# A change to a kernel

A Trainium2 kernel in raw Bass. Each change is traced through the code before it is run; then its result is given, and at the end why.

## The inputs

From the reference program:

~~~python
D_MODEL = 1024
BATCH = 1
SEQ = 1024
DEPTH = 1
DEC_BATCH = 1
DEC_SEQ = 32
PAST_LEN = 512
CHUNK = 64
D_PLE = 256
D_MIX = D_MODEL
D_A = D_MIX // 4
H_A = 4
GMLP_CHUNK = 128
D_B = D_MIX // 4
CONV_W = 3
D_C = D_MIX // 2
H_C = 4
DV_C = D_C // H_C
DK_C = DV_C // 2
GATE_RANK = 16
GATE_TAU = 16.0
D_FF = 2816
EPS = 1e-6
SPLIT_SIZES = (D_A, D_A, D_B, D_B, D_B, H_C * DK_C, H_C * DK_C, D_C, D_C, GATE_RANK)
P_TOT = sum(SPLIT_SIZES)
SPLIT_IDX = tuple(int(s) for s in np.cumsum(SPLIT_SIZES)[:-1])
kernel_name = "hybrid_streaming_gmlp_conv_gla_step"
_drawn_inputs = setup_inputs
def setup_inputs(seed: int = 0) -> dict:
    key = jax.random.key(seed)
    ks = jax.random.split(key, 32)
    def nrm(k, shape, scale=1.0):
        return jax.random.normal(k, shape, jnp.float32) * scale
    def gain(k, shape):
        return 1.0 + 0.05 * jax.random.normal(k, shape, jnp.float32)
    return {
        "x_prompt": nrm(ks[0], (BATCH, SEQ, D_MODEL)),
        "x_sample": nrm(ks[1], (DEC_BATCH, DEC_SEQ, D_MODEL)),
        "p_prompt": nrm(ks[2], (DEPTH, BATCH, SEQ, D_PLE)),
        "p_sample": nrm(ks[3], (DEPTH, DEC_BATCH, DEC_SEQ, D_PLE)),
        "state_conv": nrm(ks[4], (DEPTH, DEC_BATCH, CONV_W - 1, D_B)),
        "state_gla": nrm(ks[5], (DEPTH, DEC_BATCH, H_C, DK_C, DV_C), 0.5),
        "norm_ffn1": gain(ks[6], (DEPTH, D_MODEL)),
        "w_ffn1_gate": nrm(ks[7], (DEPTH, D_MODEL, D_FF), D_MODEL ** -0.5),
        "w_ffn1_up": nrm(ks[8], (DEPTH, D_MODEL, D_FF), D_MODEL ** -0.5),
        "w_ffn1_down": nrm(ks[9], (DEPTH, D_FF, D_MODEL), D_FF ** -0.5),
        "norm_mix": gain(ks[10], (DEPTH, D_MODEL)),
        "w_in": nrm(ks[11], (DEPTH, D_MODEL, P_TOT), D_MODEL ** -0.5),
        "w_s": nrm(ks[12], (DEPTH, H_A, GMLP_CHUNK, GMLP_CHUNK), GMLP_CHUNK ** -0.5),
        "b_s": 1.0 + 0.01 * jax.random.normal(ks[13], (DEPTH, H_A, GMLP_CHUNK), jnp.float32),
        "conv_w": nrm(ks[14], (DEPTH, CONV_W, D_B), CONV_W ** -0.5),
        "w_gate2": nrm(ks[15], (DEPTH, GATE_RANK, H_C * DK_C), GATE_RANK ** -0.5),
        "b_gate2": nrm(ks[16], (DEPTH, H_C * DK_C), 0.1),
        "gla_norm": gain(ks[17], (DEPTH, D_C)),
        "w_o": nrm(ks[18], (DEPTH, D_MIX, D_MODEL), D_MIX ** -0.5),
        "norm_ffn2": gain(ks[19], (DEPTH, D_MODEL)),
        "w_ffn2_gate": nrm(ks[20], (DEPTH, D_MODEL, D_FF), D_MODEL ** -0.5),
        "w_ffn2_up": nrm(ks[21], (DEPTH, D_MODEL, D_FF), D_MODEL ** -0.5),
        "w_ffn2_down": nrm(ks[22], (DEPTH, D_FF, D_MODEL), D_FF ** -0.5),
        "norm_ple": gain(ks[23], (DEPTH, D_MODEL)),
        "w_ple_gate": nrm(ks[24], (DEPTH, D_MODEL, D_MODEL), D_MODEL ** -0.5),
        "w_ple_proj": nrm(ks[25], (DEPTH, D_PLE, D_MODEL), D_PLE ** -0.5),
        "final_norm": gain(ks[26], (D_MODEL,)),
    }
def setup_inputs(seed=0):
    import zlib
    import numpy as np
    out = dict(_drawn_inputs(seed))
    spreads = {}
    factors = {'b_s': 8.0, 'gla_norm': 3.966, 'norm_ffn2': 3.879, 'norm_ple': 8.0}
    for name, (base, spread) in spreads.items():
        noise = np.random.default_rng([zlib.crc32(name.encode()), seed]).standard_normal(out[name].shape)
        drawn = base * np.exp(spread * noise) if base else spread * noise
        out[name] = __import__('jax').numpy.asarray(drawn.astype(out[name].dtype))
    for name, factor in factors.items():
        out[name] = (out[name] * factor).astype(out[name].dtype)
    return out
~~~

## The kernel

This version passes the check below. Parts that the changes do not touch are left out, as marked.

~~~python
from contextlib import ExitStack
import concourse.bass as bass
from concourse import mybir
P = 128
F32 = mybir.dt.float32
F32R = mybir.dt.float32r
ALU = mybir.AluOpType
ACT = mybir.ActivationFunctionType
def hybrid_trunk(nc, a, o):
    (y_prompt, y_sample, conv_prompt, gla_prompt, conv_sample, gla_sample, v_sample) = o
    depth, batch, seq, d_ple = a["p_prompt"].shape
    _, dec_batch, dec, d = a["x_sample"].shape[0:1] + a["x_sample"].shape[0:1] + a["x_sample"].shape[1:]
    assert depth == 1 and batch == 1 and dec_batch == 1
    ff = a["w_ffn1_gate"].shape[2]
    T = seq + dec
    KT = d // P
    FT = ff // P
    NB = 3
    TB = T // NB
    assert TB * NB == T and TB <= 512 and FT % 2 == 0
    NTILE = seq // P
    heads, dk, dv = a["state_gla"].shape[2:]
    L = 64
    NPAIR = heads // 2
# ... lines 25 to 47 left out
    SET_A, SET_B = 0, 1
# ... lines 49 to 61 left out
    u_va = [take_unit(g) for g in g_va]
# ... lines 63 to 67 left out
    g_r = g_big[NTILE:] + [take((SET_B, SET_A)[i % 2]) for i in range(3)]
    u_r = u_big[NTILE:] + [take_unit(g) for g in g_r[1:]]
    g_wo = [take((SET_A, SET_B)[j % 2]) for j in range(KT)]
    u_wo = [take_unit(g) for g in g_wo]
# ... lines 72 to 98 left out
    def drained(u, n, i=0):
        f, local = u // UNITS, u % UNITS
        if local < UP_UNITS:
            return DRAINS * f + 4 * local + n - 2 + 8 * i
        return DRAINS * f + 4 * UP_UNITS + NPROD * (local - UP_UNITS) + n - 2
# ... lines 104 to 108 left out
    for n, (idx, only) in enumerate(order):
# ... lines 110 to 126 left out
    with ctx:
        base = (nc.sbuf_base + 63) // 64 * 64
        top = [base]
        def at(name, shape, dt=F32, offset=None):
            n = 4
            for s in shape[1:]:
                n *= s
            if offset is None:
                offset = top[0]
                top[0] += (n + 31) // 32 * 32
            return nc.alloc_sbuf_tensor_at(name, shape, dt, offset=offset)
        ident = at("ident", [P, P])
        ones = at("ones", [P, P])
        rows = at("rows", [P, P])
# ... lines 141 to 148 stand in the diff
        late = x
        SLOT = 2 * KP * HT * 4
        OPS = top[0]
        STAGE = OPS + NPROD * SLOT
        RING = STAGE + 4 * KT * P * 4
# ... lines 154 to 159 left out
        HOLE = SLOT // 2 - HT * 4
# ... lines 161 to 182 left out
        mix = at("mix", [P, 12, T], F32, OPS + 4 * SLOT)
        K_, KE, V_, VA, Q_ = 0, 2, 4, 8, 10
# ... lines 185 to 187 left out
        ke_n = at("ke_n", [P, 2, 2 * P])
        v_n = at("v_n", [P, D_C])
        a_t = at("a_t", [P, heads, P])
        va_n = at("va_n", [P, d_a])
        ws_t = at("ws_t", [P, heads, P])
        bias = at("bias", [P, NPAIR, P])
# ... lines 194 to 201 left out
        osq = at("osq", [P, T])
        assert top[0] <= SPARE
        reset = osq
        sum_of = {1: at("acc1", [P, T], F32, OPS + 4 * SLOT + HOLE), 2: r,
# ... lines 206 to 228 left out
        gl_parts = at("gl_parts", [P, T], F32R, offset=st_a.manual_sbuf_range[0])[0:GL_ROWS]
        w2_parts = at("w2_parts", [P, 2 * P], F32R, offset=v_n.manual_sbuf_range[0])[0:GL_ROWS]
        ws_in = st_q
        flat = mix[:].rearrange("p a b -> p (a b)")
# ... lines 233 to 240 stand in the diff
        x_half = nc.dram_tensor("x_half", [P, KT // 2, T], F32).ap()
        hop = nc.dram_tensor("h_ops", [PAIRS, P, NPROD, HT], F32).ap()
        def sem(name):
            return ctx.enter_context(nc.semaphore(name))
# ... lines 245 to 251 left out
        dve_rd = sem("dve_rd")
# ... lines 253 to 264 left out
        hop_out = sem("hop_out")
# ... lines 266 to 271 stand in the diff
        full = [sem("full_a"), sem("full_b")]
# ... lines 273 to 283 left out
        x_sq = sem("x_sq")
        xh_used = sem("xh_used")
        xg_hi = sem("xg_hi")
# ... lines 287 to 293 stand in the diff
        r_set = sem("r_set")
# ... lines 295 to 341 left out
        yb_set = sem("yb_set")
# ... lines 343 to 352 stand in the diff
        y_hi = sem("y_hi")
# ... lines 354 to 357 left out
        p_lo = sem("p_lo")
# ... lines 359 to 424 left out
        r_sample = ps[:, SETS[SET_A], TB:TB + dec]
        r_sample_ffn = ps[:, 4, TB:TB + dec]
        def r_banks(norm):
            return 0 if norm == 0 else 6
# ... lines 429 to 435 stand in the diff
            return xin_a[:, t, :] if t < X_LOW else xin_b[:, t - X_LOW, :]
# ... lines 437 to 444 stand in the diff
            return (xh if norm == 1 else xh3)[:, j, :]
        def xl_of(norm, j):
            return xl[:, j, :] if norm == 1 else xl3[j // KP][:, j % KP, :]
        def sq_of(norm, j):
            return {1: sq1[j % 2], 2: sq2, 3: sq3[j % 2]}[norm]
        def y_out(t):
            return wpst[:, t % 2, :] if t % 4 < 2 else wst[t % 2][:].rearrange("p a b -> p (a b)")
# ... lines 452 to 459 stand in the diff
            if t == NTILE:
                return ps[:, b, 0:KT * dec].rearrange("p (j n) -> p j n", n=dec)
# ... lines 462 to 505 left out
        def _(sp):
# ... lines 507 to 597 left out
            for i, c in enumerate(tiles):
                load(u_va[0] + i, column_tile(a["w_in"], slice(c * P, c * P + P)))
                if i == 1:
# ... lines 601 to 607 stand in the diff
                    for h in range(heads):
                        sp.dma_start(bias[64 * (h % 2):64 * (h % 2) + 64, h // 2, :],
# ... lines 610 to 622 left out
            sp.dma_start(v_sample[0, 0], va_n[0:dec, :]).then_inc(state_out, 16)
            sp.wait_ge(z_set, 2)
            with nc.allow_non_contiguous_dma("two columns of z a stream, 1024 numbers in all"):
                for c in range(2):
                    for dst, end in ((conv_prompt, seq + 2), (conv_sample, ZW)):
                        sp.dma_start(dst[0, 0][:, c * P:c * P + P].rearrange("w p -> p w"),
                                     zp[:, c, end - 2:end]).then_inc(state_out, 16)
# ... lines 630 to 636 stand in the diff
# ... lines 637 to 671 left out
        def _(pool):
# ... lines 673 to 678 left out
            def w_sums(u, i=0):
                npair = pairs_of(u)
                m = slice(0, npair)
                first = u % UNITS == 0
# ... lines 683 to 712 left out
            pool.memset(ones[:], 1.0).then_inc(ones_set, 1)
            pool.memset(eps[:], EPS).then_inc(ones_set, 1)
            pool.memset(ident[:], 0.0).then_inc(ones_set, 1)
            pool.wait_ge(ones_set, 3)
# ... lines 717 to 723 stand in the diff
# ... lines 724 to 735 left out
            pool.memset(ke_n[:], 0.0).then_inc(zeroed, 1)
# ... lines 737 to 763 left out
            for c in range(2):
                pool.memset(zp[:, c, 0:2], 0.0)
                first = row_of["state_conv"] + c
# ... lines 767 to 800 left out
        def _(act):
# ... lines 802 to 813 left out
            def x_square(t):
                w = P if t < NTILE else dec
                act.wait_ge(x_in[t], 16)
                if t > 0:
                    act.wait_ge(x_sq, t)
                act.activation(x_scratch[0:w], x_tokens(t), ACT.Square, accum_out=ss[0:w, t:t + 1]).then_inc(x_sq, 1)
# ... lines 820 to 823 left out
            def x_hi(norm, j):
                act.activation(xh_of(norm, j), x[:, j, :], ACT.Copy, scale=gain(norm, j)).then_inc(xg_hi, 1)
            def square(norm, j):
                before = (KT - 1) * (norm - 1)
                if norm != 2 and j > 2:
# ... lines 829 to 852 stand in the diff
# ... lines 853 to 860 left out
                act.activation(wr_hi[idx][:, 0:npair], src, ACT.Copy).then_inc(wop_hi, 1)
            def x_part_hi(f, idx, m):
                k, t = {0: (1, 1), 1: (2, 1), 5: (2, 2), 7: (1, 2)}[idx]
                act.activation(x_op_hi(f, idx)[:, m, :], x_block(k, t, m), ACT.Copy,
                               scale=gain(2 * f, 2 * m + k - 1)).then_inc(xop_hi, 1)
            def y12(f, m, idx):
                act.activation(x_op_raw(f, idx)[:, m, :], x_block(1, 2, m), ACT.Copy,
                               scale=gain(2 * f, 2 * m)).then_inc(y12_set, 1)
            def t1_hi(f, m, n):
                act.wait_ge(t1_raw, n)
                act.activation(x_op_hi(f, 3)[:, m, :], x_op_raw(f, 3)[:, m, :], ACT.Copy,
                               scale=gain(2 * f, 2 * m)).then_inc(xop_hi, 1)
# ... lines 873 to 945 left out
            def down(f, w):
# ... lines 947 to 949 left out
                for idx in (0, 1, 3, 2, 4, 5, 6):
# ... lines 951 to 963 left out
                    if before == NQ - 1:
# ... lines 965 to 983 left out
                        elif idx == 6:
                            act.wait_ge(dve_rd, drained(u, 7))
                            x_hi(norm, KT - 1)
                            square(norm, KT - 1)
            def ffn_rest(f):
# ... lines 989 to 995 left out
                for w in range(DOWN_UNITS):
# ... lines 997 to 1003 stand in the diff
# ... lines 1004 to 1013 left out
            def first_hi(n):
                act.wait_ge(w0_landed[n // 2], 16)
                act.activation(wr_hi[FIRST_RING[n]][:], w_block(0, *FIRST_LEFT[n]), ACT.Copy).then_inc(wop_hi, 1)
# ... lines 1017 to 1050 left out
            act.wait_ge(x_sq, NTILE + 1)
# ... lines 1052 to 1057 left out
            act.wait_ge(t1_raw, 1)
# ... lines 1059 to 1071 stand in the diff
            first_sum(1, 3, hq[:, 5, :])
            w_op_hi(2, 0)
            w_op_hi(2, 1)
            for n, q in enumerate((0, 2, 1, 3)):
# ... lines 1076 to 1079 left out
            w_op_hi(2, 4)
# ... lines 1081 to 1089 stand in the diff
            act.activation(gl_parts, gl, ACT.Copy).then_inc(gl_set, 1)
            split_hi(u_qkv[0])
            for c in range(NPAIR):
                s, use = g_z[c]
                act.wait_ge(full[s], use + 1)
                act.activation(mix[:, KE + c, :].rearrange("p (b n) -> p b n", b=NB), banks(s), ACT.Abs,
                               bias=cols[:, row_of["b_gate2"] + c:row_of["b_gate2"] + c + 1]
                               ).then_inc(z_abs, 1)
                act.wait_ge(z_abs, c + 1)
                act.activation(mix[:, KE + c, :], mix[:, KE + c, :], ACT.Exp, scale=-1.0).then_inc(z_exp, 1)
# ... lines 1100 to 1114 left out
            def mixers(p, e, w=P):
                t = 2 * p + e
                first = isinstance(t, int) and t == 0
# ... lines 1118 to 1130 left out
                act.activation(wh[n % 2][:], wst[n % 2][:], ACT.Copy).then_inc(w_hi, 1)
# ... lines 1132 to 1134 left out
                act.activation(v_n[0:w, :], ps[0:w, 3, :], ACT.Copy).then_inc(v_n_set, 1)
                act.wait_ge(ln_mean, t + 1)
                act.activation(ln[0:w, 8:9], ln[0:w, 7:8], ACT.Sqrt, bias=eps[0:w]).then_inc(ln_root, 1)
                act.wait_ge(o_full, t + 1)
                act.activation(mix[:, V_:V_ + heads, bass.ds(t * P, w)],
# ... lines 1140 to 1157 stand in the diff
                    act.wait_ge(yb_set, c)
                tap = row_of["conv_w"] + c
                act.activation(cacc, zp[:, c, 0:ZW - 2], ACT.Copy, scale=cols[:, tap:tap + 1]
                               ).then_inc(conv_begun, 1)
            def gate_silu(h):
                s, use = g_r[h]
                act.wait_ge(free[s], released[s][use])
                act.activation(r_gate[:], r_gate[:], ACT.Silu).then_inc(r_silu, 1)
            def y_part(k):
                if k < KT - 1:
                    act.wait_ge(xh_used, k + 1)
                else:
                    act.wait_ge(full[g_r[3][0]], g_r[3][1] + 1)
                if k < 2:
                    act.wait_ge(ya_set, k + 1)
                elif k < 4:
                    act.wait_ge(yb_set, k - 1)
                elif k < KT - 1:
                    act.wait_ge(yc_set, k - 3)
                else:
                    act.wait_ge(yc_last, 1)
                act.activation(xh[:, k, :], y_of(k), ACT.Copy).then_inc(y_hi, 1)
            act.wait_ge(o_set, NTILE + 1)
# ... lines 1181 to 1194 stand in the diff
            gate_silu(2)
            for k in range(1, KT - 1):
                y_part(k)
            split_hi(u_wo[1])
            gate_silu(3)
            y_part(KT - 1)
            for j in range(KT):
                if 0 < j < KT - 1:
# ... lines 1203 to 1209 stand in the diff
                s, use = g_wo[j]
# ... lines 1211 to 1238 left out
            for m in range(KP):
# ... lines 1240 to 1246 stand in the diff
            t4_hi(1)
            first_gate_end(1)
            ffn_rest(1)
            for j in range(KT):
                if j == 0:
                    p_hi_round(0)
# ... lines 1253 to 1265 stand in the diff
                        act.wait_ge(ple_set, j)
# ... lines 1267 to 1298 left out
        def _(dve):
            def split_lo(n, width=P):
                b = n % 2
                dve.wait_ge(w_hi, n + 1)
                if width == rank:
                    dve.tensor_tensor(rank_parts(b, 1), rank_columns(b), rank_parts(b, 0).bitcast(F32),
                                      ALU.subtract).then_inc(w_lo, 1)
                else:
                    dve.tensor_tensor(wl[b][:], staged(n)[:], wh[b][:].bitcast(F32), ALU.subtract
                                      ).then_inc(w_lo, 1)
            def x_lo(norm, j):
                dve.wait_ge(xg_hi, xg_before(norm) + j + 1)
                dve.scalar_tensor_tensor(xl_of(norm, j), x[:, j, :], gain(norm, j),
                                         xh_of(norm, j).bitcast(F32), ALU.mult, ALU.subtract
                                         ).then_inc(xg_lo, 1)
            def x_copy(t):
# ... lines 1315 to 1322 stand in the diff
            def add_square(norm, j):
                dve.wait_ge(sq_set, KT * (norm - 1) + j + 1)
                if j > 1:
                    dve.wait_ge(sq_added, (KT - 1) * (norm - 1) + j - 1)
                dve.tensor_tensor(sum_of[norm][:], sum_of[norm][:], sq_of(norm, j)[:], ALU.add
                                  ).then_inc(sq_added, 1)
# ... lines 1329 to 1701 left out
            dve.wait_ge(x_sq, KP + 1)
# ... lines 1703 to 1713 left out
# ... lines 1714 to 1720 stand in the diff
# ... lines 1721 to 1724 left out
            dve.wait_ge(r_set, 1)
            dve.wait_ge(act_rd, 2)
            dve.wait_ge(dve_rd, 2)
# ... lines 1728 to 1754 left out
            def keep(use, slot):
# ... lines 1756 to 1762 stand in the diff
# ... lines 1763 to 1825 left out
            def mixers(p, e, w=P):
                t = 2 * p + e
                first = isinstance(t, int) and t == 0
# ... lines 1829 to 1897 left out
            def scale_r(h):
# ... lines 1899 to 1901 left out
                else:
# ... lines 1903 to 1925 stand in the diff
                for m in range(1, 3):
                    if m > 1:
                        dve.wait_ge(conv_acc, 2 * c + m - 1)
                    tap = row_of["conv_w"] + 2 * m + c
                    dve.scalar_tensor_tensor(cacc, zp[:, c, m:m + ZW - 2], cols[:, tap:tap + 1], cacc,
                                             ALU.mult, ALU.add).then_inc(conv_acc, 1)
            def y_part(k):
                dve.wait_ge(y_hi, k + 1)
                dve.tensor_tensor(xl[:, k, :], y_of(k), xh[:, k, :].bitcast(F32), ALU.subtract
                                  ).then_inc(y_lo, 1)
# ... lines 1936 to 1955 stand in the diff
            dve.wait_ge(r_silu, heads)
            dve.tensor_tensor(mix[:, V_ + heads - 1, :], mix[:, V_ + heads - 1, :], r_gate[:], ALU.mult
# ... lines 1958 to 2005 left out
# ... lines 2006 to 2012 stand in the diff
            first_gate_end(1)
            ffn_rest(1)
            def p_lo_round(g):
# ... lines 2016 to 2018 left out
                dve.tensor_tensor(hp_lo[:, :, cs], p_ps(g)[:, :, 0:w], hp_hi[:, :, cs].bitcast(F32), ALU.subtract
                                  ).then_inc(p_lo, 1)
# ... lines 2021 to 2024 left out
            for j in range(KT):
# ... lines 2026 to 2032 stand in the diff
                    dve.wait_ge(r_set, 4)
                elif j < KT - 1:
                    split_lo(u_ple[j + 1])
# ... lines 2036 to 2091 left out
        def _(pe):
            def wait_free(s, use):
                if use > 0:
# ... lines 2095 to 2149 stand in the diff
                out = bank_of(u, idx)
# ... lines 2151 to 2166 left out
            def up_unit(u, i=0):
# ... lines 2168 to 2170 left out
                first = local == 0
                if local > 1:
                    pe.wait_ge(dve_rd, drained(u - 2, 4, i))
                elif not first:
                    pe.wait_ge(r_set, 2 * f + 1)
# ... lines 2176 to 2178 left out
                if not first:
                    pe.wait_ge(dve_rd, drained(u - 1, 1, i))
                else:
                    pe.wait_ge(free[SET_B], released[SET_B][g_wo[-1][1]])
# ... lines 2183 to 2197 stand in the diff
                product(u, 6, i, first)
# ... lines 2199 to 2228 left out
            def second_unit():
                product(1, 0)
                pe.wait_ge(act_rd, 2)
                product(1, 1)
# ... lines 2233 to 2239 stand in the diff
                product(1, 3, ready=True)
                pe.wait_ge(act_rd, nth(3, 1, 3))
                product(1, 5)
                pe.wait_ge(dve_rd, drained(1, 2))
                product(1, 6, ready=True)
            def down_unit(f, w):
                u = UNITS * f + UP_UNITS + w
                for idx in range(NPROD):
                    if idx == 0:
                        pe.wait_ge(dve_rd, drained(u - 2, 4 if w < 2 else 7))
                    elif idx == 1:
                        pe.wait_ge(dve_rd, drained(u - 1, 1 if w == 0 else 2))
                    elif idx == 3:
                        pe.wait_ge(dve_rd, drained(u - 1, 3 if w == 0 else 6))
# ... lines 2254 to 2300 left out
            def project_rank(n, s):
                pe.wait_ge(w_lo, n + 1)
                for k in range(KT):
                    pe.wait_ge(xg_lo, xg_before(1) + k + 1)
                    for x_ in (xh, xl):
                        for blk in range(NB):
                            last = pe.matmul(ps[0:GL_ROWS, SETS[s] + blk, 0:TB], wh[n % 2][:, k, 0:GL_ROWS],
                                             x_[:, k, blk * TB:blk * TB + TB],
                                             start=k == 0 and x_ is xh, stop=k == KT - 1 and x_ is xl)
                    if k == KT - 1:
                        last.then_inc(full[s], 1)
# ... lines 2312 to 2318 stand in the diff
                pe.wait_ge(w2_low, 1)
# ... lines 2320 to 2327 left out
            pe.wait_ge(r_set, 2)
# ... lines 2329 to 2335 left out
            def mixers(p, e, w=P):
                t = 2 * p + e
                first = isinstance(t, int) and t == 0
# ... lines 2339 to 2418 left out
                                         start=False, stop=c == NPAIR - 1 and m == nblk - 1)
# ... lines 2420 to 2452 stand in the diff
            ffn(1)
            def p_round(g):
                if g == 0:
                    pe.wait_ge(p_in, 48)
                elif g == 1:
                    pe.wait_ge(dve_rd, drained(2 * UNITS - 1, 7))
                else:
                    pe.wait_ge(p_lo, 1)
                for t in range(4 * g, min(4 * g + 4, NTILE + 1)):
                    w = P if t < NTILE else dec
                    for c in range(2):
                        last = pe.transpose(p_ps(g)[:, c, t % 4 * P:t % 4 * P + w],
                                            pnat[0:w, t, c * P:c * P + P], ident[0:w, 0:w])
                last.then_inc(p_full, 1)
# ... lines 2467 to 2472 left out
            for j in range(KT - 1):
                wait_free(*g_gate[j])
# ... lines 2475 to 2482 stand in the diff
                    pe.wait_ge(wp_lo, 1)
                else:
                    pe.wait_ge(ple_set, j)
                    pe.wait_ge(wp_lo, 2)
                ple_proj(j, range(NB), lambda blk: SETS[SET_B] + blk).then_inc(full[SET_B], 1)
            def out_tile(t):
# ... lines 2489 to 2491 left out
                t0 = t * P if t < NTILE else T - P
# ... lines 2493 to 2524 left out
def kernel(**inputs):
# ... lines 2526 to 2534 left out
    depth, _, seq, _ = inputs["p_prompt"].shape
    d = inputs["x_prompt"].shape[2]
    _, batch, dec, _ = inputs["p_sample"].shape
    heads, dk, dv = inputs["state_gla"].shape[2:]
# ... lines 2539 to 2546 left out
~~~

## The check

Each version is built for the chip and then run in the instruction-level simulator with its race detector on. The run must end, and the outputs must be finite and agree with the reference within bounds. A version can fail by a data race, a semaphore race, a deadlock, NaN or inf, wrong values, a read of memory that it has not written, or a refusal by the build. The simulator fills memory that was never written with NaN and refuses most reads of bytes that still belong to an earlier tile.

## Change 1, to the kernel above

~~~diff
--- before.py
+++ after.py
@@ -141,8 +141,8 @@
         cols = at("cols", [P, 48])
         eps = at("eps", [P, 1])
         ss = at("ss", [P, NTILE + 1])
-        rcol = at("rcol", [P, heads * (NTILE + 1)])
-        ricol = at("ricol", [P, heads * (NTILE + 1)])
+        rcol = at("rcol", [P, NTILE + 1])
+        ricol = at("ricol", [P, NTILE + 1])
         r = at("r", [P, T])
         x_at = top[0]
         x = at("x", [P, KT, T])
@@ -233,8 +233,10 @@
         ZW = T + 4
         zp = flat[:, 0:2 * ZW].rearrange("p (c t) -> p c t", c=2)
         cacc = flat[:, 2 * ZW:3 * ZW - 2]
-        r_gate = at("r_gate", [P, T], offset=ke_n.manual_sbuf_range[0])
-        assert ke_n.manual_sbuf_range[0] + T * 4 <= a_t.manual_sbuf_range[1] and 3 * ZW <= 4 * T
+        or_tile = [at(f"or_tile{b}", [P, T], F32, RING + b * T * 4)[:, 0:seq] for b in range(2)]
+        r_gate = at("r_gate", [P, T], offset=RING + 2 * T * 4)
+        or_samples = at("or_samples", [P, heads, dec], F32, RING + 3 * T * 4)
+        assert or_samples.manual_sbuf_range[1] <= a_t.manual_sbuf_range[1] and 3 * ZW <= 4 * T
         ps = ctx.enter_context(nc.psum_tensor("ps", [P, 8, 512], F32))
         SETS = (0, 3)
         x_dram = nc.dram_tensor("x_spill", [P, KT, T], F32).ap()
@@ -266,6 +268,9 @@
         hop_in = [sem(f"hop_in{n}") for n in range(NPROD)]
         hop_hi = sem("hop_hi")
         hop_lo = sem("hop_lo")
+        log_set = sem("log_set")
+        o_log_set = sem("o_log_set")
+        o_scaled = sem("o_scaled")
         w_landed = [sem(f"w_landed{b}") for b in range(2)]
         w_hi = sem("w_hi")
         w_lo = sem("w_lo")
@@ -287,7 +292,6 @@
         xg_lo = sem("xg_lo")
         sq_set = sem("sq_set")
         sq_added = sem("sq_added")
-        rs_cols = sem("rs_cols")
         rms_set = sem("rms_set")
         inv_set = sem("inv_set")
         r_full = sem("r_full")
@@ -343,10 +347,6 @@
         yc_set = sem("yc_set")
         yc_last = sem("yc_last")
         osq_set = sem("osq_set")
-        os_cols = sem("os_cols")
-        orms_set = sem("orms_set")
-        oinv_set = sem("oinv_set")
-        or_samples = sem("or_samples")
         or_full = sem("or_full")
         o_normed = sem("o_normed")
         r_silu = sem("r_silu")
@@ -429,7 +429,7 @@
         def r_sample_of(norm):
             if norm == 0:
                 return ps[:, 2, TB:TB + dec]
-            return r_sample if norm % 2 else r_sample_ffn
+            return {1: r_sample, 2: r_sample_ffn, 3: ps[:, 3, TB:TB + dec]}[norm]
         def x_tokens(t):
             if t == NTILE:
                 return xin_s[0:dec, :]
@@ -437,8 +437,6 @@
         def first_result(n, t):
             b = {(1, 1): 0, (2, 1): 4, (1, 2): 0, (2, 2): 2}[n, t]
             return ps[:, b:b + 2, 0:TQ]
-        def or_sample(h):
-            return ps[:, SETS[g_r[1][0]], TB + h * dec:TB + (h + 1) * dec]
         def y_of(k):
             return mix[:, (VA, VA + 1, Q_, Q_ + 1, V_, V_ + 1, V_ + 2, V_ + 3)[k], :]
         def xh_of(norm, j):
@@ -452,8 +450,6 @@
         def p_ps(g):
             b = (4, 6, 4)[g]
             return ps[:, b:b + 2, :]
-        def sums_bank(norm):
-            return 3 if norm == 3 else 6
         X_BANKS = (2, 4, 0, 2, 4, 6, 2, 6, 2)
         def x_ps(t):
             b = X_BANKS[t]
@@ -601,7 +597,7 @@
                     for j in range(KT):
                         sp.wait_ge(dve_rd, drained(UNITS - NQ + j // 2, NPROD))
                         sp.dma_start(x_dram[:, j, :], x[:, j, :]).then_inc(spilled, 16)
-                    sp.wait_ge(rs_cols, 1)
+                    sp.wait_ge(r_full, 2)
                     sp.wait_ge(prod, made(UNITS - 1, 6))
                     for m in range(GL_ROWS // rank):
                         sp.dma_start(w2[m * rank:m * rank + rank, :], a["w_gate2"][0]).then_inc(mix_in, 16)
@@ -630,7 +626,7 @@
             for j in range(KT):
                 if j == 4:
                     sp.wait_ge(state_out, 16 * N_STATE_OUT)
-                    sp.wait_ge(os_cols, heads)
+                    sp.wait_ge(or_full, heads + 1)
                 load(u_wo[j], column_tile(a["w_o"], slice(j * P, j * P + P)))
                 if j == 0:
                     sp.wait_ge(ya_set, 2)
@@ -717,7 +713,7 @@
             pool.affine_select(out=ident[:], in_=ident[:], compare_op=ALU.not_equal, fill=1.0, base=0,
                                pattern=[[-1, P]], channel_multiplier=1).then_inc(ones_set, 1)
             ffn(0)
-            pool.wait_ge(rs_cols, 1)
+            pool.wait_ge(r_full, 2)
             pool.memset(reset[:], 1.0).then_inc(reset_set, 1)
             pool.wait_ge(reset_set, 1)
             pool.memset(reset[:].rearrange("p (b n) -> p b n", n=dec)[:, 0:T // dec:L // dec, 0:1], 0.0
@@ -829,24 +825,25 @@
                     act.wait_ge(sq_added, before + j - 2)
                 if norm == 2 and j > 1:
                     act.wait_ge(sq_added, before + j - 1)
-                act.activation((sum_of[norm] if j == 0 else sq_of(norm, j))[:], x[:, j, :], ACT.Square
-                               ).then_inc(sq_set, 1)
-            def norm_roots(norm):
-                if norm == 0:
-                    act.wait_ge(x_sq, NTILE + 1)
-                    sums_ = ss
-                else:
-                    act.wait_ge(rs_cols, norm)
-                    sums_ = ps[:, sums_bank(norm), :]
-                act.activation(rcol[:, 0:NTILE], sums_[:, 0:NTILE], ACT.Sqrt, bias=eps[:], scale=1.0 / d)
-                act.activation(rcol[0:dec, NTILE:NTILE + 1], sums_[0:dec, NTILE:NTILE + 1], ACT.Sqrt,
+                act.activation((sum_of[norm] if j == 0 else sq_of(norm, j))[:], x[:, j, :], ACT.Square,
+                               scale=float(d) ** -0.5).then_inc(sq_set, 1)
+            def first_norm_roots():
+                act.wait_ge(x_sq, NTILE + 1)
+                act.activation(rcol[:, 0:NTILE], ss[:, 0:NTILE], ACT.Sqrt, bias=eps[:], scale=1.0 / d)
+                act.activation(rcol[0:dec, NTILE:NTILE + 1], ss[0:dec, NTILE:NTILE + 1], ACT.Sqrt,
                                bias=eps[0:dec], scale=1.0 / d).then_inc(rms_set, 1)
-            def norm_copies(norm):
+            def first_norm_copies():
+                act.wait_ge(r_full, 1)
+                act.activation(r[:, 0:seq].rearrange("p (b n) -> p b n", b=2), ps[:, 0:2, :], ACT.Copy)
+                act.activation(r[:, seq:T], r_sample_of(0), ACT.Copy
+                               ).then_inc(r_set, 1)
+            def norm_scale(norm):
                 act.wait_ge(r_full, norm + 1)
-                act.activation(r[:, 0:seq].rearrange("p (b n) -> p b n", b=2), ps[:, r_banks(norm):r_banks(norm) + 2, :],
-                               ACT.Copy)
-                act.activation(r[:, seq:T], r_sample_of(norm), ACT.Copy
-                               ).then_inc(r_set, 1)
+                act.activation(r[:, seq:T], r_sample_of(norm), ACT.Ln, bias=eps[:])
+                act.activation(r[:, 0:seq].rearrange("p (b n) -> p b n", b=2),
+                               ps[:, r_banks(norm):r_banks(norm) + 2, :], ACT.Ln, bias=eps[:]).then_inc(log_set, 1)
+                act.wait_ge(log_set, norm)
+                act.activation(r[:], r[:], ACT.Exp, scale=-0.5).then_inc(r_set, 1)
             def w_op_hi(u, idx, i=0):
                 npair = pairs_of(u)
                 if idx in (0, 1, 6):
@@ -997,7 +994,6 @@
                     down(f, w)
             def first_gate_end(f):
                 u = UNITS * f
-                norm_copies(2 * f)
                 w_op_hi(u + 1, 0)
                 w_op_hi(u + 1, 1)
                 w_op_hi(u + 1, 3)
@@ -1059,13 +1055,13 @@
             first_sum(1, 0, hq[:, 0, :])
             act.wait_ge(t3_raw, KP)
             act.activation(x_op_hi(0, 4)[:], x_op_raw(0, 4)[:], ACT.Copy).then_inc(xop_hi, 1)
-            norm_roots(0)
+            first_norm_roots()
             t1_hi(0, 0, 1)
             t1_hi(0, 1, 1)
             first_sum(1, 2, hq[:, 3, :])
             t1_hi(0, 2, 1)
             t1_hi(0, 3, 1)
-            norm_copies(0)
+            first_norm_copies()
             w_op_hi(1, 5)
             w_op_hi(1, 6)
             t4_hi(0)
@@ -1081,9 +1077,8 @@
             w_op_hi(2, 5)
             w_op_hi(2, 6)
             ffn_rest(0)
-            norm_roots(1)
             split_hi(u_va[1])
-            norm_copies(1)
+            norm_scale(1)
             act.wait_ge(mix_in, 16 * N_MIX_IN)
             act.activation(w2_parts, w2[0:GL_ROWS, :], ACT.Copy).then_inc(w2_set, 1)
             act.wait_ge(free[g_gl[0]], released[g_gl[0]][g_gl[1]])
@@ -1140,18 +1135,29 @@
                                ps[:, 6, :].rearrange("p (h i) -> p h i", h=heads)[:, :, 0:w], ACT.Copy
                                ).then_inc(o_set, 1)
             over_token_tiles(act, mixers)
-            def o_square(h):
-                if h > 0:
-                    act.wait_ge(os_cols, h)
-                act.activation(osq[:], mix[:, V_ + h, :], ACT.Square).then_inc(osq_set, 1)
-            def o_roots():
-                act.wait_ge(os_cols, heads)
-                by_head = [t.rearrange("p (h t) -> p h t", h=heads)
-                           for t in (rcol[:], ps[:, 6, 0:heads * (NTILE + 1)])]
-                act.activation(by_head[0][:, :, 0:NTILE], by_head[1][:, :, 0:NTILE], ACT.Sqrt,
-                               bias=eps[:], scale=1.0 / dv)
-                act.activation(by_head[0][0:dec, :, NTILE], by_head[1][0:dec, :, NTILE], ACT.Sqrt,
-                               bias=eps[0:dec], scale=1.0 / dv).then_inc(orms_set, 1)
+            def o_square(n):
+                if n == 0:
+                    act.activation(or_samples[:], mix[:, V_:V_ + heads, seq:T], ACT.Square, scale=float(dv) ** -0.5
+                                   ).then_inc(osq_set, 1)
+                    return
+                if n > 1:
+                    act.wait_ge(or_full, n)
+                act.activation(osq[:, 0:seq], mix[:, V_ + n - 1, 0:seq], ACT.Square, scale=float(dv) ** -0.5
+                               ).then_inc(osq_set, 1)
+            def o_log(n):
+                act.wait_ge(or_full, n + 1)
+                if n == 0:
+                    act.activation(or_samples[:].rearrange("p h n -> p (h n)"), ps[:, 6, 0:heads * dec], ACT.Ln,
+                                   bias=eps[:]).then_inc(o_log_set, 1)
+                    return
+                if n > 2:
+                    act.wait_ge(o_normed, n - 2)
+                act.activation(or_tile[n % 2].rearrange("p (b n) -> p b n", b=2), ps[:, 6:8, :], ACT.Ln,
+                               bias=eps[:]).then_inc(o_log_set, 1)
+            def o_scale(n):
+                act.wait_ge(o_log_set, n + 1)
+                t_ = or_samples[:].rearrange("p h n -> p (h n)") if n == 0 else or_tile[n % 2]
+                act.activation(t_, t_, ACT.Exp, scale=-0.5).then_inc(o_scaled, 1)
             def conv_first(c):
                 act.wait_ge(z_set, c + 1)
                 if c > 0:
@@ -1181,14 +1187,23 @@
             act.wait_ge(g_cum, 2)
             o_square(0)
             o_square(1)
+            o_log(0)
             conv_first(0)
             split_hi(u_r[2])
+            o_log(1)
             o_square(2)
+            o_log(2)
             o_square(3)
-            o_roots()
+            for n in range(3):
+                o_scale(n)
             gate_silu(0)
+            conv_first(1)
             split_hi(u_r[3])
-            conv_first(1)
+            o_log(3)
+            o_square(4)
+            o_log(4)
+            o_scale(3)
+            o_scale(4)
             gate_silu(1)
             split_hi(u_wo[0])
             y_part(0)
@@ -1203,7 +1218,7 @@
                     split_hi(u_wo[j + 1])
                 if j == KT - 3:
                     act.wait_ge(state_out, 16 * N_STATE_OUT)
-                    act.wait_ge(os_cols, heads)
+                    act.wait_ge(or_full, heads + 1)
                     w_op_hi(UNITS, 0)
                     w_op_hi(UNITS, 1)
                     w_op_hi(UNITS, 3)
@@ -1240,7 +1255,7 @@
                 t3_late_hi(m)
             for m in range(KP):
                 x_part_hi(1, 5, m)
-            norm_roots(2)
+            norm_scale(2)
             first_sum(UNITS, 2, sr[:, 1, :])
             w_op_hi(UNITS, 6)
             first_sum(UNITS, 3, sr[:, 2, :])
@@ -1253,13 +1268,12 @@
                     p_hi_round(1)
                     act.wait_ge(p_in, 48)
                     act.activation(wph[:, :, 0:P], wpst[:, :, 0:P], ACT.Copy).then_inc(wp_hi, 1)
-                    norm_roots(3)
                     p_hi_round(2)
+                    norm_scale(3)
                 elif j < KT - 1:
                     split_hi(u_ple[j + 1])
                 if j == 0:
                     act.activation(wph[:, :, P:d], wpst[:, :, P:d], ACT.Copy).then_inc(wp_hi, 1)
-                    norm_copies(3)
                 if j < KT - 1:
                     act.wait_ge(free[SET_A], released[SET_A][g_gate[j][1]])
                     if j > 0:
@@ -1315,8 +1329,8 @@
                 dve.wait_ge(xt_full, t + 1)
                 dve.tensor_copy(x[:, :, rows_of(t)], x_ps(t)[:, :, 0:rows_of(t).stop - t * P]
                                 ).then_inc(xt_dve, 1)
-            def finish_norm(norm):
-                dve.wait_ge(rms_set, norm + 1)
+            def first_norm_inverse():
+                dve.wait_ge(rms_set, 1)
                 dve.reciprocal(ricol[:, 0:NTILE], rcol[:, 0:NTILE])
                 dve.reciprocal(ricol[0:dec, NTILE:NTILE + 1], rcol[0:dec, NTILE:NTILE + 1]
                                ).then_inc(inv_set, 1)
@@ -1714,7 +1728,7 @@
             dve.wait_ge(xop_hi, X_OP_AT[0][4, 0])
             dve.tensor_tensor(x_op_lo(0, 4)[:], x_op_raw(0, 4)[:], x_op_hi(0, 4)[:].bitcast(F32), ALU.subtract
                               ).then_inc(xop_lo, 1)
-            finish_norm(0)
+            first_norm_inverse()
             t4_pieces(0, KP // 2, KP)
             for m in range(KP):
                 t1_lo(0, m)
@@ -1756,7 +1770,6 @@
                 src = result(use)
                 dve.tensor_tensor(blocks(mix[:, slot, :]), src, blocks(r[:]), ALU.mult
                                   ).then_inc(free[use[0]], 1)
-            finish_norm(1)
             split_lo(u_va[1])
             dve.wait_ge(r_set, 2)
             s, use = g_gl
@@ -1903,23 +1916,17 @@
                     dve.wait_ge(o_full, NTILE + 1)
                 dve.tensor_tensor(blocks(r_gate[:]), src, blocks(r[:]), ALU.mult
                                   ).then_inc(free[g_r[h][0]], 1)
-            def o_invert():
-                dve.wait_ge(orms_set, 1)
-                by_head = [t[:].rearrange("p (h t) -> p h t", h=heads) for t in (ricol, rcol)]
-                dve.reciprocal(by_head[0][:, :, 0:NTILE], by_head[1][:, :, 0:NTILE])
-                dve.reciprocal(by_head[0][0:dec, :, NTILE], by_head[1][0:dec, :, NTILE]
-                               ).then_inc(oinv_set, 1)
             def o_gain(h):
                 return cols[:, row_of["gla_norm"] + h:row_of["gla_norm"] + h + 1]
             def o_norm_samples():
-                dve.wait_ge(or_samples, 1)
+                dve.wait_ge(o_scaled, 1)
                 for h in range(heads):
                     o_ = mix[:, V_ + h, seq:T]
-                    dve.scalar_tensor_tensor(o_, or_sample(h), o_gain(h), o_, ALU.mult, ALU.mult)
+                    dve.scalar_tensor_tensor(o_, or_samples[:, h, :], o_gain(h), o_, ALU.mult, ALU.mult)
             def o_norm(h):
-                dve.wait_ge(or_full, h + 1)
-                o_ = mix[:, V_ + h, 0:seq].rearrange("p (b n) -> p b n", b=2)
-                dve.scalar_tensor_tensor(o_, ps[:, 6:8, :], o_gain(h), o_, ALU.mult, ALU.mult
+                dve.wait_ge(o_scaled, h + 2)
+                o_ = mix[:, V_ + h, 0:seq]
+                dve.scalar_tensor_tensor(o_, or_tile[(h + 1) % 2], o_gain(h), o_, ALU.mult, ALU.mult
                                          ).then_inc(o_normed, 1)
             def conv(c):
                 dve.wait_ge(conv_begun, c + 1)
@@ -1936,20 +1943,18 @@
             scale_r(0)
             conv(0)
             split_lo(u_r[2])
-            o_invert()
-            split_lo(u_r[3])
-            conv(1)
             o_norm_samples()
             o_norm(0)
+            conv(1)
+            o_norm(1)
+            split_lo(u_r[3])
             scale_r(1)
-            o_norm(1)
+            split_lo(u_wo[0])
+            y_part(0)
             o_norm(2)
+            o_norm(3)
             scale_r(2)
-            split_lo(u_wo[0])
-            for k in range(4):
-                y_part(k)
-            o_norm(3)
-            for k in range(4, KT - 1):
+            for k in range(1, KT - 1):
                 y_part(k)
             scale_r(3)
             split_lo(u_wo[1])
@@ -2006,7 +2011,6 @@
             for m in range(KP):
                 x_part_lo(1, 5, m)
             second_sum(UNITS, UP_UNITS, 1, sr[:, 0, :])
-            finish_norm(2)
             t4_pieces(1, 0, KP)
             t4_sum(1)
             w_op_lo(UNITS, 6)
@@ -2026,7 +2030,6 @@
                 if j == 0:
                     p_lo_round(0)
                     p_lo_round(1)
-                    finish_norm(3)
                     p_lo_round(2)
                     wp_part_lo(0, slice(0, P))
                     split_lo(u_ple[1])
@@ -2095,55 +2098,46 @@
                     pe.wait_ge(free[s], released[s][use - 1])
                 else:
                     pe.wait_ge(dve_rd, drained(UNITS - 1, 6))
-            def three_passes(out, w_hi_, w_lo_, x_hi_, x_lo_, blks, start, stop, after=None):
-                for n, (w_, x_) in enumerate(((w_hi_, x_hi_), (w_hi_, x_lo_), (w_lo_, x_hi_))):
-                    if after is not None and n > 0:
-                        after(n - 1)
+            def three_passes(out, w_hi_, w_lo_, x_hi_, x_lo_, blks, start, stop):
+                for w_, x_ in ((w_hi_, x_hi_), (w_hi_, x_lo_), (w_lo_, x_hi_)):
                     for blk in blks:
                         last = pe.matmul(out(blk), w_, x_[:, blk * TB:blk * TB + TB],
                                          start=start and w_ is w_hi_ and x_ is x_hi_,
                                          stop=stop and w_ is w_lo_)
                 return last
-            def project(n, s, ready=None, hooks={}, norm=1, tell_used=False, between=None):
+            def project(n, s, ready=None, hooks={}, norm=1, tell_used=False):
                 pe.wait_ge(w_lo, n + 1)
                 b = n % 2
                 for k in range(KT):
                     if ready is not None:
                         pe.wait_ge(ready[0], ready[1] + k + 1)
                     last = three_passes(lambda blk: ps[:, SETS[s] + blk, 0:TB], wh[b][:, k, :], wl[b][:, k, :],
-                                        xh_of(norm, k), xl_of(norm, k), range(NB), k == 0, k == KT - 1,
-                                        None if between is None else lambda n: between(3 * k + n))
+                                        xh_of(norm, k), xl_of(norm, k), range(NB), k == 0, k == KT - 1)
                     if k == KT - 1:
                         last.then_inc(full[s], 1)
                     elif tell_used:
                         last.then_inc(xh_used, 1)
-                    if between is not None:
-                        between(3 * k + 2)
                     if k in hooks:
                         hooks[k]()
-            def sums(column_sums, rows_sem, rows_val, signal, c0=0, bank=6, t0=0, t1=NTILE + 1):
-                if t0 == 0:
-                    pe.wait_ge(rows_sem, rows_val)
-                for t in range(t0, t1):
-                    w = P if t < NTILE else dec
-                    last = pe.matmul(ps[0:w, bank, c0 + t:c0 + t + 1], column_sums[:, t * P:t * P + w],
-                                     ones[:, 0:1], start=True, stop=True)
-                if t1 == NTILE + 1:
-                    last.then_inc(signal, 1)
+            def means(squares, bank):
+                for b in range(2):
+                    last = pe.matmul(ps[:, bank + b, :], ones[:], squares[:, b * seq // 2:(b + 1) * seq // 2],
+                                     start=True, stop=True)
+                return last
             def across(out, inv, c):
                 w = out.shape[1]
                 return pe.matmul(out, inv[0:w, c:c + 1].broadcast_to([w, P]), ident[0:w, 0:w],
                                  start=True, stop=True)
-            def spread(c0, signal, bank=6):
+            def norm_means(norm):
+                pe.wait_ge(sq_added, (KT - 1) * norm)
+                pe.matmul(r_sample_of(norm), ones[:], sum_of[norm][:, seq:T], start=True, stop=True)
+                means(sum_of[norm], r_banks(norm)).then_inc(r_full, 1)
+            def first_norm_spread():
+                pe.wait_ge(inv_set, 1)
+                across(r_sample_of(0), ricol, NTILE)
                 for t in range(NTILE):
-                    last = across(ps[:, bank + t // 4, t % 4 * P:t % 4 * P + P], ricol, c0 + t)
-                last.then_inc(signal, 1)
-            def norm_sums(norm):
-                sums(sum_of[norm], sq_added, (KT - 1) * norm, rs_cols, bank=sums_bank(norm))
-            def norm_spread(norm):
-                pe.wait_ge(inv_set, norm + 1)
-                across(r_sample_of(norm), ricol, NTILE)
-                spread(0, r_full, r_banks(norm))
+                    last = across(ps[:, r_banks(0) + t // 4, t % 4 * P:t % 4 * P + P], ricol, t)
+                last.then_inc(r_full, 1)
             def product(u, idx, i=0, ready=False, beside={}):
                 f = u // UNITS
                 npair = pairs_of(u)
@@ -2183,15 +2177,14 @@
                 product(u, 1, i, first)
                 pe.wait_ge(act_rd, nth(3, v, 1, i))
                 product(u, 2, i, first)
-                if first:
-                    norm_sums(2)
                 if not first:
                     pe.wait_ge(dve_rd, drained(u - 1, 3, i))
                 product(u, 3, i, first)
+                if first:
+                    pe.wait_ge(dve_rd, drained(u, 1))
+                    norm_means(2)
                 pe.wait_ge(act_rd, nth(3, v, 2, i))
                 product(u, 4, i, first)
-                if first:
-                    norm_spread(2 * f)
                 pe.wait_ge(act_rd, nth(3, v, 3, i))
                 product(u, 5, i, first)
                 pe.wait_ge(dve_rd, drained(u, 2, i))
@@ -2233,7 +2226,7 @@
                 pe.wait_ge(act_rd, nth(3, 1, 1))
                 product(1, 2, ready=True)
                 pe.wait_ge(dve_rd, 2)
-                norm_spread(0)
+                first_norm_spread()
                 pe.wait_ge(act_rd, nth(3, 1, 2))
                 product(1, 4, ready=True)
                 pe.wait_ge(r_set, 1)
@@ -2312,7 +2305,7 @@
             wait_free(*g_gl)
             project_rank(u_gl, SET_A)
             wait_free(*g_va[0])
-            project(u_va[0], SET_B, hooks={1: lambda: norm_sums(1), 4: lambda: norm_spread(1)})
+            project(u_va[0], SET_B, hooks={1: lambda: norm_means(1)})
             wait_free(*g_va[1])
             def gate_z(c):
                 s, use = g_z[c]
@@ -2420,33 +2413,23 @@
                 last.then_inc(o_full, 1)
                 beside((6, 7))
             over_token_tiles(pe, mixers)
-            def o_sums(n):
-                h, part = (n - 2) // 7, (n - 2) % 7
-                if n < 2 or part > 3 or h >= heads:
-                    return
-                if n == 2:
+            def o_means(n):
+                pe.wait_ge(osq_set, n + 1)
+                if n == 0:
                     pe.wait_ge(o_set, NTILE + 1)
-                sums(osq, osq_set, h + 1, os_cols, h * (NTILE + 1), t0=2 * part,
-                     t1=2 * part + 2 if part < 3 else NTILE + 1)
-            def o_spread(h):
-                pe.wait_ge(oinv_set, 1)
-                if h > 0:
-                    pe.wait_ge(o_normed, h)
-                spread(h * (NTILE + 1), or_full)
-            def o_spread_samples():
-                pe.wait_ge(oinv_set, 1)
-                for h in range(heads):
-                    last = across(or_sample(h), ricol, h * (NTILE + 1) + NTILE)
-                last.then_inc(or_samples, 1)
-            r_hooks = [{}, {2: lambda: (o_spread_samples(), o_spread(0)), 5: lambda: o_spread(1)},
-                       {0: lambda: o_spread(2), 3: lambda: o_spread(3)}]
-            r_between = [o_sums, lambda n: o_sums(n + 3 * KT), None]
+                    last = pe.matmul(ps[:, 6, 0:heads * dec], ones[:], or_samples[:].rearrange("p h n -> p (h n)"),
+                                     start=True, stop=True)
+                else:
+                    pe.wait_ge(o_log_set, n)
+                    last = means(osq, 6)
+                last.then_inc(or_full, 1)
+            r_hooks = [{0: lambda: o_means(0), 2: lambda: o_means(1), 5: lambda: o_means(2)},
+                       {0: lambda: o_means(3), 5: lambda: o_means(4)}, {}]
             for done_with_bank in (gm_set, va_n_set, a_bounded):
                 pe.wait_ge(done_with_bank, NTILE + 1)
             for h in range(1, heads):
                 wait_free(*g_r[h])
-                project(u_r[h], g_r[h][0], hooks=r_hooks[h - 1], tell_used=h == heads - 1,
-                        between=r_between[h - 1])
+                project(u_r[h], g_r[h][0], hooks=r_hooks[h - 1], tell_used=h == heads - 1)
             for j in range(KT):
                 wait_free(*g_wo[j])
                 project(u_wo[j], g_wo[j][0], (y_lo, 0) if j == 0 else None, tell_used=j == KT - 1)
@@ -2475,8 +2458,8 @@
                 if j == 0:
                     pe.wait_ge(dve_rd, drained(2 * UNITS - 1, 6))
                 project(u_ple[j], SET_A, (xg_lo, xg_before(3)) if j == 0 else None,
-                        {1: lambda: p_round(0), 3: lambda: p_round(1), 6: lambda: norm_sums(3),
-                         7: lambda: (p_round(2), pe.wait_ge(p_lo, 2), norm_spread(3))} if j == 0 else {}, norm=3)
+                        {1: lambda: p_round(0), 3: lambda: p_round(1), 5: lambda: p_round(2),
+                         6: lambda: (pe.wait_ge(p_lo, 2), norm_means(3))} if j == 0 else {}, norm=3)
                 if j == 0:
                     wait_free(*g_proj[0])
                     pe.wait_ge(p_lo, NROUND)
~~~

### Trace

**Step 1. Hunks in order.**
- `rcol`, `ricol` shrink to `NTILE + 1` = 9 columns.
- `or_tile` (two) sit at RING and RING+4224, `r_gate` at RING+8448, `or_samples` at RING+12672 for 512 bytes; a new assert bounds them by the end of `a_t`.
- `log_set`, `o_log_set`, `o_scaled` are added. `rs_cols`, `os_cols`, `orms_set`, `oinv_set` and the semaphore `or_samples` go.
- `r_sample_of(3)` moves from bank 0 to bank 3, columns 352:384. `or_sample` and `sums_bank` go.
- SP and Pool wait on `r_full` 2, and SP and ACT on `or_full` 5, instead of the removed semaphores.
- ACT: `square` gains a scale; `norm_scale` does Ln then Exp; `o_square` is rewritten; `o_log`, `o_scale` are new; the tail order changes.
- DVE: `finish_norm` is kept for norm 0 only, `o_invert` goes, `o_norm` reads SBUF, and the order changes.
- PE: `means`, `norm_means` and `o_means` replace sums and spreads, at moved hooks.

**Step 2. Arithmetic.** Square with `scale=float(d) ** -0.5` gives x²/d. A matmul with `ones[:]` as stationary sums over partitions and gives the mean on all 128 rows. `Ln(mean + eps)` followed by `Exp(-0.5 *)` is the reciprocal root. Heads use `dv` = 128, one partition tile each. The first norm still divides `ss` by d in its Sqrt. The values agree with the old formula up to table error. Each `means` matmul writes 512 fp32, exactly one bank.

**Step 3. `log_set` and `r`.** Norms 1, 2, 3 each add one and wait for 1, 2, 3. The Exp waits for the later of two FIFO Ln instructions. For norm 2 `sum_of` is `r` itself; the Ln overwrites it only after `act.wait_ge(r_full, norm + 1)`, an increment on PE's last read. That aliasing is closed.

**Step 4. Does `osq` get overwritten early?** `o_square(1)` is its first use, after `g_cum` 2. `o_square(2)` waits `or_full` 2, so means 0 and 1 have read. `o_square(4)` waits `or_full` 4, so means 3 has read. Banks 6 and 7: `o_means(n)` waits `o_log_set` n, so log n-1 has read them. At n = 4 that is logs 0 to 3.

**Step 5. `or_tile` parity.** `o_log(3)` reuses tile 1 after `o_normed` 1, which is `o_norm(0)` reading `or_tile[1]`. `o_log(4)` reuses tile 0 after `o_normed` 2. `o_norm(3)` waits `o_scaled` 5, reached by five `o_scale` calls. `o_norm_samples` waits 1. Counts match.

**Step 6. Is the reused SBUF dead?** The assert demands RING+13184 at or below the end of `a_t`. `ke_n`, `v_n` and `a_t` are 2048 bytes each, so at least 7040 bytes precede `ke_n`; which tiles hold them is left out. ACT's writes follow `o_set` 9. PE's later use follows `gm_set`, `va_n_set`, `a_bounded` at 9. `va_n`, read by the `v_sample` store, lies above `a_t`. No printed live reader is hit.

**Step 7. Can the gate phase deadlock?** ACT's `o_log(2)` needs `or_full` 3, from hook 5 of `u_r[1]`, whose weights are already split. ACT then runs `gate_silu(0)`, `conv_first(1)`, `split_hi(u_r[3])`. DVE reaches `conv(1)`, `o_norm(1)`, `split_lo(u_r[3])`, `scale_r(1)`. `o_log(4)` needs `or_full` 5 from hook 5 of `u_r[2]`, and `o_normed` 2, both reachable. DVE's `y_part(0)` needs `y_hi` 1, which needs `xh_used` 1 from `u_r[3]`; that project needs `split_lo(u_r[3])` and the release in `scale_r(1)`, both earlier on DVE. No cycle appears.

**Step 8. Norm 1.** `norm_means(1)` runs at hook 1 of the `u_va[0]` project in banks 3 to 5, writing bank 0 and banks 6, 7. The gate-rank group in bank 0 is already complete in PE order, so the start flag harms nothing. DVE reads `g_gl` only after `r_set` 2, hence after ACT's bank 0 read, and its release gates the next use of set A. Closed.

**Step 9. Norm 2.** `norm_means(2)` follows product 3 and `drained(u, 1)`. It writes banks 4, 6, 7. ACT's `first_sum(UNITS, 2, ...)` stands after `norm_scale(2)`, which waits for `r_full` 3, so it cannot read alongside. The next unit waits `r_set` 3 before product 0. The bank map and DVE's drain numbering are left out, so the last detail of product placement is not shown. Nothing printed makes a cycle.

**Step 10. Norm 3, accumulation.** Hook 6 runs inside the open group of `project(u_ple[0], SET_A)` in banks 0 to 2. Would a start flag in bank 0 wipe it? The Trainium skill's PSUM page says a first matmul clears the written bits of the whole bank in the quadrants it covers. The move to bank 3 avoids that. `pe.wait_ge(p_lo, 2)` frees banks 6, 7 from round 1; round 2 uses 4, 5.

**Step 11. Norm 3, who may write bank 3 next?** ACT reads it in `act.activation(r[:, seq:T], r_sample_of(norm), ACT.Ln, ...)`. PE goes on with k = 7, then `wait_free(*g_proj[0])`, `p_lo` NROUND, `wp_lo` 1, then `ple_proj(j, range(NB), lambda blk: SETS[SET_B] + blk)` into banks 3, 4, 5. Does any of these waits imply that Ln is done?
- `wait_free` covers the previous use of set B, in the output projection.
- `p_lo` 3 follows `p_hi_round(2)`, which ACT issues before `norm_scale(3)`.
- `wp_lo` 1 follows `wp_hi` 1, earlier still on ACT.

None is downstream of the Ln. Formerly the sample sat in bank 0, whose next writer at j = 1 waits for `free[SET_A]`, which follows use of `r`.

**Step 12. Is it a conflict?** The columns differ: 352:384 read, 0:352 written. The PSUM page states that two engines on one bank and quadrant collide even at disjoint columns, and that the guard must be by bank. After `r_full` PE has only the nine matmuls of k = 7 before bank 3, while ACT issues the small Ln first, possibly behind a table load. Timing may keep them apart, but no semaphore does. The body of `ple_proj` is left out; a wait there would be another closure.

**Step 13. Weighing.** The counts, the parity and the queue order of the gate phase close. The one opening is ACT's read of bank 3 against PE's first `ple_proj` write. The forecast is a data race by PSUM bank there, with a pass possible if the disjoint columns or the short read escape the detector.

Verdict before the run: it fails with a data race (chance of passing: 42 in 100).

### Result

The version failed with a data race.

~~~text
PsumBankConflict: PSUM bank conflict (core 0): Activation READ(ps) and the earlier PE WRITE(ps) both use PSUM bank 3, partitions 0-31, and nothing orders them: the earlier instruction is PE instruction #13802 and engine Activation is only synchronized with PE instructions through #13783.
Prior Instruction I-14277 :  PE Matmult out=[dt.float32@ps_set+1536:[[4096, 128], [1, 352]]] in=[dt.float32r@hp_hi_148_set+1056:[[2112, 128], [1, 352]], dt.float32r@wph_155_set+1024:[[2048, 128], [1, 128]]] start_tensor_calc=False stop_tensor_calc=False tile_size=(128, 128) tile_position=(0, 0) 
Current Instruction I-2379 : ACT Activation wait:S[r_full]>=4 out=[dt.float32@r_57_set+1024:[[1056, 128], [1, 32]]] in=[dt.float32@ps_set+1888:[[4096, 128], [1, 32]], dt.float32@eps_53_set:[[1, 128], [1, 1]], 1, 0] func=ActivationFunctionType.Ln 
~~~

## Trying a fix

Step 11 found it: ACT's Ln, released by `r_full` 4, reads column 352 of bank 3 (1888 = 1536 + 352); PE #13802, a `ple_proj` matmul, already wrote columns 0:352. The deleted `inv_set` wait ordered them; PE must wait for `log_set` 3 before that projection.

~~~diff
--- before.py
+++ after.py
@@ -2463,4 +2463,5 @@
                 if j == 0:
                     wait_free(*g_proj[0])
+                    pe.wait_ge(log_set, 3)
                     pe.wait_ge(p_lo, NROUND)
                     pe.wait_ge(wp_lo, 1)
~~~

`log_set` reaches 3 on the second Ln of `norm_scale(3)`, behind the sample Ln in ACT's queue, so bank 3 and banks 6 and 7 are read before PE goes on. ACT needs only `r_full` 4 and round 2, both issued earlier by PE, so no cycle is visible. Norms 1 and 2 ran before this stop without a complaint. The remaining risk is a later fault in the unprinted output tiles or in the values. Chance of passing: 86 in 100.

The patched version passed the check.

The run confirms the cure in the simulator; the patched version was not run on a chip. PE waits for both Lns, slightly more than bank 3 needs, and gives up running `ple_proj` ahead of them. "ACT needs only `r_full` 4 and round 2" is false: `act.wait_ge(p_in, 48)` also stands before `norm_scale(3)`, and the bodies of the `p_hi_round` calls are left out. "The deleted `inv_set` wait ordered them" is inexact: the Ln is new with the change, and that wait ordered the old Sqrt reads of bank 3 before the projection.

## Why change 1 failed

The deciding rule is in the Trainium skill's PSUM page: two engines on one bank and quadrant must be ordered, even at disjoint columns. By that page a chip would raise a collision error and could return wrong data when the two overlap. Before the change bank 3 held norm 3's sums. ACT's read of them raised `rms_set`, DVE's reciprocals then raised `inv_set`, and `norm_spread(3)` made PE wait for that.

The trace in hindsight. Steps 11 and 12 decided it, and their finding holds: three waits that do not follow the Ln, and a guard needed by bank. Step 4 is wrong in one detail: `o_square(1)` is not the first use of `osq`, because `reset = osq` and Pool writes that buffer earlier. Step 11 is incomplete on the kernel before the change: bank 3 already held norm 3's sums there, protected through `rms_set` and `inv_set`. The result settles step 12's doubt about a wait inside the left-out body of `ple_proj`: none ordered the pair. Step 12's "Timing may keep them apart" is not settled: the message calls the PE write the earlier one, but does not say whether the two overlapped in time. The result also settles step 13's doubt whether disjoint columns escape the detector. Step 7's "No cycle appears" fits a run that reached norm 3. Steps 6 and 9 rested partly on left-out lines (the tiles before `ke_n`, the bank map); the patched version, which keeps those lines, supports both in the simulator.

To carry over. When an engine reads a PSUM bank, check that every access by another engine to the same bank and 32-partition quadrant is ordered before or after that read, whatever columns each uses. Removing a round trip between engines can remove that order.
